# A change to a kernel

A Trainium2 kernel in raw Bass. Each change is traced through the code before it is run; then its result is given, and at the end why.

## The inputs

From the reference program:

~~~python
D_MODEL = 1024
BATCH = 1
SEQ = 128
DEPTH = 2
DEC_BATCH = 1
DEC_SEQ = 512
PAST_LEN = 128
GRID_W = 64
Q_BLOCK = 128
HEAD_DIM = 64
ROPE_BASE = 10000.0
EPS = 1e-6
NEG_INF = -1e30
A_HEADS = 4
A_QK = 32
A_V = 64
B_HEADS = 4
B_KV = 2
WINDOW = 128
C_HEADS = 4
C_KV = 2
D_HEADS = 4
D_Q_LORA = 256
D_KV_LORA = 128
D_NOPE = 64
D_ROPE = 32
D_V = 64
D_QK = D_NOPE + D_ROPE
N_BRANCH = 4
BRANCH_W = 256
PEER_HEADS = 8
PEER_KEYS = 128
PEER_EXPERTS = PEER_KEYS * PEER_KEYS
PEER_QDIM = 256
PEER_HALF = PEER_QDIM // 2
PEER_TOPK = 16
PEER_CHUNK = 128
IN_SIZES = (A_HEADS * 2 * A_QK, A_HEADS * 2 * A_QK, A_HEADS * A_V,
            B_HEADS * HEAD_DIM, B_KV * HEAD_DIM, B_KV * HEAD_DIM,
            C_HEADS * HEAD_DIM, C_KV * HEAD_DIM, C_KV * HEAD_DIM,
            D_Q_LORA, D_KV_LORA, D_ROPE, N_BRANCH * D_MODEL)
IN_COLS = sum(IN_SIZES)
kernel_name = 'hybrid_diffusion_prefix_trunk_step'
~~~

The reference program's inputs, by name, type and shape:

~~~text
x_prompt: float32 [1, 128, 1024]
x_sample: float32 [1, 512, 1024]
c: float32 [1, 1024]
cache_a_k: float32 [1, 2, 128, 4, 2, 32]
cache_a_v: float32 [1, 2, 128, 4, 64]
cache_b_k: float32 [1, 2, 128, 2, 64]
cache_b_v: float32 [1, 2, 128, 2, 64]
cache_c_k: float32 [1, 2, 128, 2, 64]
cache_c_v: float32 [1, 2, 128, 2, 64]
cache_d_ckv: float32 [1, 2, 128, 128]
cache_d_krope: float32 [1, 2, 128, 32]
c_ctx: float32 [1024]
ada_w: float32 [2, 1024, 6144]
ada_b: float32 [2, 6144]
norm1_g: float32 [2, 1024]
norm2_g: float32 [2, 1024]
w_in: float32 [2, 1024, 6304]
a_lam: float32 [2, 4, 32]
a_qk_g: float32 [2, 2, 32]
a_subln_g: float32 [2, 64]
b_sink: float32 [2, 4]
b_qk_g: float32 [2, 2, 64]
c_qk_g: float32 [2, 2, 64]
d_qnorm_g: float32 [2, 256]
d_kvnorm_g: float32 [2, 128]
w_d_qb: float32 [2, 256, 384]
w_d_kvb: float32 [2, 128, 512]
d_qk_g: float32 [2, 2, 96]
w_branch: float32 [2, 4, 256, 1024]
w_out: float32 [2, 1024, 1024]
peer_wq: float32 [2, 1024, 2048]
peer_subkeys: float32 [2, 8, 2, 128, 128]
peer_u: float32 [2, 16384, 1024]
peer_v: float32 [2, 16384, 1024]
~~~

## The kernel

This version passes the check below. Parts that the changes do not touch are left out, as marked.

~~~python
import math
from contextlib import ExitStack
import numpy as np
import concourse.bass as bass
from concourse import mybir
F32 = mybir.dt.float32
U32 = mybir.dt.uint32
ALU = mybir.AluOpType
ACT = mybir.ActivationFunctionType
AX = mybir.AxisListType
P = 128
D = 1024
DC = D // P
DEPTH = 2
LAT, CTX, PAST = 512, 128, 128
TOK = LAT + CTX
KEYS = LAT + PAST + CTX
NEWK = LAT + PAST
TILES = TOK // P
KTILES = KEYS // P
EPS = 1e-6
NEG = -1e30
LOWEST = -3.0e38
A_QK, HD, D_QK, D_NOPE, D_ROPE = 32, 64, 96, 64, 32
HEADS = 4
SCALE = {"A": A_QK ** -0.5, "B": HD ** -0.5, "C": HD ** -0.5, "D": D_QK ** -0.5}
PH, PK, TOPK = 8, 128, 16
SUB = 2 * PH
E1 = PK
RING = 4
SLOT = 1280
N_ADA, N_FM, N_V, N_GATE, N_WOUT, N_WQ = 48, 14, 4, 32, 8, 16
B_FM = N_ADA
B_V = B_FM + N_FM
B_DQ = B_V + N_V
B_KV = B_DQ + 1
B_GATE = B_KV + 1
B_WOUT = B_GATE + N_GATE
B_WQ = B_WOUT + N_WOUT
BLOCKS = B_WQ + N_WQ
assert BLOCKS % RING == 0 and B_GATE % RING == 0
PER_SLOT = BLOCKS // RING
G_ADAB, G_N1, G_N2 = 0, 96, 112
G_AQ, G_AK, G_BQ, G_BK, G_CQ, G_CK = range(128, 134)
G_QA, G_CKV, G_DQ, G_DK, G_SUB = 134, 136, 137, 138, 139
G_LAM, G_SINK, G_LINIT, G_LREST = 140, 268, 272, 273
G_ALL = 274
C_ONES, C_G32, C_G64, C_RA, C_RB, C_RD, C_ID, C_PREV, C_NEXT, C_IOTA, C_SEL = [P * i for i in range(11)]
C_I16 = P * 11
C_EPS = C_I16 + 16
C_ALL = C_EPS + 1
TRIG = 6 * LAT
class Arena:
    def __init__(self, tensor, start, size):
        self.tensor, self.at, self.end = tensor, start, size
    def take(self, *dims):
        n = int(np.prod(dims))
        ap = self.tensor[:, self.at:self.at + n]
        self.at += n
        assert self.at <= self.end, (self.at, self.end)
        if len(dims) == 2:
            ap = ap.rearrange("p (a b) -> p a b", a=dims[0])
        if len(dims) == 3:
            ap = ap.rearrange("p (a b c) -> p a b c", a=dims[0], b=dims[1])
        return ap
def build(nc, xT, csT, consts, trig, vecs, ada, wfm, wv, wdq, wkv, wgate, wout, wq, subk, uT, vtab,
          cache_k, cache_kr, cache_v, yT, st_k, st_kr, st_v):
    gates = nc.dram_tensor("gates_by_expert", (E1, P, TOK), F32, kind="Internal").ap()
# ... lines 69 to 71 left out
    NI = len(items)
    ROPED = {"aq", "ak", "bq", "bk", "cq", "ck", "dq", "dk"}
    norm_no = {n: i for i, n in enumerate(n for n in range(NI) if items[n] not in (("qa", 0), ("kr", 0)))}
    rope_no = {n: i for i, n in enumerate(n for n in range(NI) if items[n][0] in ROPED)}
    NN, NR = len(norm_no), len(rope_no)
# ... lines 77 to 80 left out
    NU, NM = len(units), len(maps)
    NBAR = 8
    with ExitStack() as ctx:
        def sb(name, shape, dt=F32):
            return ctx.enter_context(nc.sbuf_tensor(name, shape, dt))
        def sem(name):
            return ctx.enter_context(nc.semaphore(name))
        XT = sb("XT", [P, DC, TOK])
        HT = sb("HT", [P, DC, TOK])
        WR = sb("WR", [P, RING, SLOT])
        CN = sb("CN", [P, C_ALL])
        GN = sb("GN", [P, G_ALL])
        MD = sb("MD", [P, 96])
        CS = sb("CS", [P, 16])
        SM = sb("SM", [P, 160])
        IDLE = sb("IDLE", [P, 64])
        AF = 37500
        AR = sb("AR", [P, AF])
        PS = ctx.enter_context(nc.psum_tensor("PS", [P, 8, 512], F32))
        PF = PS[:, :, :].rearrange("p a b -> p (a b)")
        def bank(b, n=512, parts=P):
            return PF[0:parts, 512 * b:512 * b + n]
# ... lines 103 to 111 left out
        MD4 = MD[:, :].rearrange("p (w c g) -> p w c g", w=6, c=DC)
        SC = SM[:, 0:32].rearrange("p (n c g) -> p n c g", n=2, c=DC)
        LAMP, LAMS, LAME, NLAM, GSUB = SM[:, 32:96], SM[:, 96:98], SM[:, 98:100], SM[:, 100:101], SM[:, 101:102]
        MX, NM_, SU, RC, ES = (SM[:, 104 + 8 * i:112 + 8 * i] for i in range(5))
        a = Arena(AR, 0, AF)
        KT = a.take(5, KEYS)
        KR = a.take(KEYS)
        DK = a.take(HEADS, KEYS)
        QT = a.take(6, TOK)
        DQ = a.take(HEADS, TOK)
        QA = a.take(2, TOK)
        VT = a.take(KTILES, 512)
        VD = a.take(KTILES, 256)
        shared = a.at
        q_ = Arena(AR, shared, AF)
        TG = q_.take(6, LAT)
        YB, SQ, YN = q_.take(2, KEYS), q_.take(2, KEYS), q_.take(2, LAT)
        STD, RST = q_.take(2, KEYS), q_.take(KEYS)
        SQX, T1, T2 = q_.take(TOK), q_.take(2, LAT), q_.take(LAT)
        t_ = Arena(AR, shared, AF)
        OUT = t_.take(8, TOK)
        heads_end = t_.at
        PB = t_.take(3, 2, 640)
        PT = t_.take(2, 640)
        u_ = Arena(AR, heads_end, AF)
        HSQ, HSTD, HRS = u_.take(2, TOK), u_.take(2, TOK), u_.take(2, TOK)
        g_ = Arena(AR, 0, shared)
        YS, SG, GM = g_.take(DC, TOK), g_.take(2, TOK), g_.take(2, TOK)
        n_ = Arena(AR, 0, AF)
        NSQ, NSTD, NRS = n_.take(DC, TOK), n_.take(TOK), n_.take(TOK)
        p_ = Arena(AR, 0, AF)
        PQ, SK = p_.take(SUB, TOK), p_.take(SUB, PK)
        V1, I1, I1F = p_.take(SUB, TOPK), p_.take(SUB, TOPK), p_.take(SUB, TOPK)
        CV, CI, CM, CE = p_.take(PH, TOPK), p_.take(PH, TOPK), p_.take(PH, TOPK), p_.take(PH, TOPK)
        CA, CB, CAF, CBF = p_.take(PH, TOPK), p_.take(PH, TOPK), p_.take(PH, TOPK), p_.take(PH, TOPK)
        EW = p_.take(3, P)
        EWT = p_.take(3, P)
        CSUM, CRC = p_.take(PH), p_.take(PH)
        HOT = p_.take(2, 8, P)
        GB = p_.take(P, P)
        S1, S2 = p_.take(SUB * PK), p_.take(SUB * PK)
        d_ = Arena(AR, 0, AF)
        UB, VB, GT, HB, AC = d_.take(4, D), d_.take(8, D), d_.take(8, TOK), d_.take(8, TOK), d_.take(DC, TOK)
        bar = sem("phase_ends")
        c_in, l_in, x_in = sem("consts_in"), sem("layer_in"), sem("x_in")
        w_in = [sem(f"weights_in{k}") for k in range(RING)]
        w_used = sem("weights_used")
        cs_ready, mod_copied, lam_sum, lam_exp = sem("cs_ready"), sem("mod_copied"), sem("lam_sum"), sem("lam_exp")
        cs_sig = sem("cs_sig")
        sq_ready, ss_ready, std_ready = sem("norm_squares"), sem("norm_sums"), sem("norm_std")
        pj_ready, y_ready, qs_ready, qstd_ready = sem("proj_ready"), sem("raw_ready"), sem("head_sums"), sem("head_std")
        yn_ready, rot_ready, t1_ready, rope_done = sem("normed"), sem("rotated"), sem("cos_part"), sem("rope_done")
        v_out = sem("v_out")
        st_out = sem("states_out")
        s_ready, nm_ready, exp_done, p_ready = sem("scores"), sem("neg_max"), sem("exp_done"), sem("probs")
        t_ready, pt_ready, pv_done, o_done = sem("probs_turned"), sem("probs_t_out"), sem("pv_done"), sem("heads_out")
        sub_sq, sub_ss, sub_std = sem("sub_squares"), sem("sub_sums"), sem("sub_std")
        g_ready, sg_ready, gm_free = sem("gate_ready"), sem("sigmoid_ready"), sem("gated")
        wo_done, q_done = sem("residual_added"), sem("peer_q_out")
        sc_ready, s_evac, cm_ready, ce_ready, tk_ready = (sem(n) for n in (
            "sub_scores", "sub_scores_out", "chosen_minus_max", "chosen_exp", "choice_ready"))
        tr_ready, ewt_ready, hot_ready, gmm_done, g_evac, gd_out = (sem(n) for n in (
            "choice_turned", "choice_t_out", "one_hots", "gates_spread", "gates_copied", "gates_stored"))
        u_in = [sem(f"u_in{k}") for k in range(4)]
        v_in, g_in = [sem(f"v_in{k}") for k in range(2)], [sem(f"g_in{k}") for k in range(2)]
        u_used, ge_done, h_ready, o_ready, ac_done = (sem(n) for n in (
            "u_used", "gelu_done", "gated_gelu", "expert_sums", "expert_sums_added"))
        y_out = sem("y_out")
        idle_cells = iter(range(64))
        def settled(eng):
            n = next(idle_cells)
            cell = IDLE[:, n:n + 1]
            if eng.engine == nc.vector.engine:
                nc.vector.memset(cell, 0.0)
            elif eng.engine == nc.scalar.engine:
                nc.scalar.copy(cell, eps)
            elif eng.engine == nc.gpsimd.engine:
                nc.gpsimd.tensor_tensor(cell, eps, eps, ALU.mult)
            else:
                nc.tensor.matmul(bank(7)[:, 508:510], ident, iota[:, 0:2], start=True, stop=True)
        def phase_end(eng, l, n):
            eng.drain().then_inc(bar, 1)
            eng.wait_ge(bar, l * (4 * NBAR) + 4 * (n + 1))
            settled(eng)
        def qcols(t):
            return slice(P * t, P * t + P)
        block = ctx.enter_context(nc.Block())
        @block.sync
        def _(sp):
            sp.dma_start(CN[:, :], consts).then_inc(c_in, 16)
            sp.dma_start(CS[:, :], csT).then_inc(c_in, 16)
            sp.dma_start(XT[:, :, :], xT).then_inc(x_in, 16)
            def load(l, n, dst, src):
                sp.wait_ge(w_used, l * BLOCKS + (n + 1))
                sp.dma_start(dst, src).then_inc(w_in[n % RING], 16)
            with sp.Fori(0, DEPTH) as l:
                sp.wait_ge(bar, l * (4 * NBAR))
                sp.dma_start(GN[:, :], vecs[l]).then_inc(l_in, 16)
                with sp.Fori(0, N_ADA // RING) as i:
                    for k in range(RING):
                        sp.wait_ge(w_used, l * BLOCKS + i * RING + (k + 1))
                        sp.dma_start(WR[:, k, 0:D], ada[l, i * RING + k]).then_inc(w_in[k], 16)
                sp.wait_ge(bar, l * (4 * NBAR) + 4)
                sp.dma_start(TG[:, :, :], trig).then_inc(l_in, 16)
                sp.dma_start(KT[:, :, LAT:NEWK], cache_k[l]).then_inc(l_in, 16)
                sp.dma_start(KR[0:D_ROPE, LAT:NEWK], cache_kr[l]).then_inc(l_in, 16)
                sp.dma_start(VT[:, 4, :], cache_v[l]).then_inc(l_in, 16)
                for n in range(N_FM):
                    load(l, B_FM + n, WR[:, (B_FM + n) % RING, 0:D], wfm[l, n])
                for n in range(N_V):
                    load(l, B_V + n, WR[:, (B_V + n) % RING, 0:D], wv[l, n])
                load(l, B_DQ, WR[:, B_DQ % RING, 0:2 * HEADS * D_QK], wdq[l])
                load(l, B_KV, WR[:, B_KV % RING, 0:HEADS * (D_QK + HD)], wkv[l])
                with sp.Fori(0, N_GATE // RING) as i:
                    for k in range(RING):
                        sp.wait_ge(w_used, l * BLOCKS + i * RING + (B_GATE + k + 1))
                        sp.dma_start(WR[:, k, 0:SLOT], wgate[l, i * RING + k]).then_inc(w_in[k], 16)
                for n in range(N_WOUT):
                    load(l, B_WOUT + n, WR[:, (B_WOUT + n) % RING, 0:D], wout[l, n])
                for n in range(N_WQ):
                    if n == RING:
                        sp.wait_ge(bar, l * (4 * NBAR) + 4 * 6)
                        sp.dma_start(SK[:, :, :], subk[l]).then_inc(l_in, 16)
                    load(l, B_WQ + n, WR[:, (B_WQ + n) % RING, 0:D], wq[l, n])
                for t in range(TILES):
                    sp.wait_ge(g_evac, l * (32 * TILES) + 32 * (t + 1) + 2)
                    sp.dma_start(gates[:, :, qcols(t)].rearrange("a b t -> b a t"), GB[:, :, :]).then_inc(gd_out, 16)
                with sp.Fori(0, E1 // 8) as i:
                    for half in range(2):
                        for k in range(4):
                            if half == 0 and k == 0:
                                sp.wait_ge(bar, l * (4 * NBAR) + 4 * 7)
                                sp.wait_ge(gd_out, l * (16 * TILES) + 16 * TILES)
                            sp.wait_ge(u_used, l * E1 + i * 8 + (4 * half + k + 1))
                            sp.dma_start(UB[:, k, :], uT[l, i * 8 + (4 * half + k)]).then_inc(u_in[k], 16)
                            if k == 0:
                                sp.wait_ge(o_ready, l * 256 + i * 16 + (8 * half + 8))
                                sp.dma_start(GT[:, 4 * half:4 * half + 4, :],
                                             gates[bass.ds(i * 8 + 4 * half, 4)].rearrange("a b t -> b a t")
                                             ).then_inc(g_in[half], 16)
                                sp.dma_start(VB[:, 4 * half:4 * half + 4, :],
                                             vtab[l, bass.ds(i * 8 + 4 * half, 4)].rearrange("a b d -> b a d")
                                             ).then_inc(v_in[half], 16)
            sp.wait_ge(bar, DEPTH * 4 * NBAR)
            sp.dma_start(yT, XT[:, :, :]).then_inc(y_out, 16)
            sp.wait_ge(y_out, 16)
            sp.wait_ge(st_out, 48 * DEPTH)
        @block.tensor
        def _(pe):
            for _ in range(RING):
                pe.nop().then_inc(w_used, 1)
            for _ in range(4):
                pe.nop().then_inc(u_used, 1)
            for _ in range(16):
                pe.nop().then_inc(o_ready, 1)
            for _ in range(2):
                pe.nop().then_inc(gmm_done, 1)
            def both(out, lhsT, rhs, start, stop, n=TOK):
                pe.matmul(out(0, 512), lhsT, rhs(0, 512), start=start, stop=stop)
                return pe.matmul(out(512, n), lhsT, rhs(512, n), start=start, stop=stop)
            def cols(base, parts=P):
                return lambda lo, hi: PF[0:parts, base + lo:base + hi]
            def weights(l, n):
                pe.wait_ge(w_in[n % RING], l * (16 * PER_SLOT) + 16 * (n // RING + 1))
                return WR[:, n % RING, :]
            def norm(l, which):
                for c in range(DC):
                    pe.wait_ge(sq_ready, l * (2 * DC) + (which * DC + c + 1))
                    last = both(cols(0), ones, lambda lo, hi: NSQ[:, c, lo:hi], c == 0, c == DC - 1)
                last.then_inc(ss_ready, 1)
            def project(l, n):
                kind, j = items[n]
                base = 1024 * (n % 2)
                if n >= 2:
                    pe.wait_ge(y_ready, l * NI + (n - 1))
                if kind == "dq":
                    w = weights(l, B_DQ)
                    if j == 0:
                        pe.wait_ge(yn_ready, l * NN + (norm_no[at_item["qa", 1]] + 1))
                        pe.wait_ge(v_out, (l + 1) * TILES)
                    for kc in range(2):
                        lhsT = w[:, kc * HEADS * D_QK + j * D_QK:kc * HEADS * D_QK + (j + 1) * D_QK]
                        last = both(cols(base, D_QK), lhsT, lambda lo, hi: QA[:, kc, lo:hi], kc == 0, kc == 1)
                    last.then_inc(w_used if j == HEADS - 1 else pj_ready, 1)
                elif kind == "dk":
                    w = weights(l, B_KV)
                    both(cols(base, D_QK), w[:, j * D_QK:(j + 1) * D_QK], lambda lo, hi: KT[:, 4, lo:hi], True, False, KEYS)
                    both(cols(base, D_QK), sel_kr, lambda lo, hi: KR[0:D_ROPE, lo:hi], False, True, KEYS).then_inc(pj_ready, 1)
                else:
                    w = weights(l, B_FM + n)
                    for c in range(DC):
                        last = both(cols(base), w[:, c * P:(c + 1) * P], lambda lo, hi: HT[:, c, lo:hi], c == 0, c == DC - 1)
                    last.then_inc(w_used, 1)
# ... lines 305 to 318 left out
            def rotate(l, n):
                if n not in rope_no:
                    return
                kind, _ = items[n]
                r = rope_no[n]
                pe.wait_ge(yn_ready, l * NN + (norm_no[n] + 1))
                if r >= 1:
                    pe.wait_ge(rope_done, l * NR + r)
                parts = D_QK if kind in ("dq", "dk") else P
                m = rot32 if kind[0] == "a" else rot96 if kind[0] == "d" else rot64
                pe.matmul(bank(6, LAT, parts), m, YN[0:parts, r % 2, :], start=True, stop=True).then_inc(rot_ready, 1)
            def values(l):
                pe.wait_ge(y_ready, l * NI + N_FM)
                for n in range(N_V):
                    w = weights(l, B_V + n)
                    for t in range(TILES):
                        for cc in range(2):
                            c = 2 * n + cc
                            last = pe.matmul(bank(t if t < 4 else 7), HT[:, c, qcols(t)], w[:, cc * 512:(cc + 1) * 512],
                                             start=c == 0, stop=c == DC - 1)
                    last.then_inc(w_used, 1)
            def d_values(l):
                pe.wait_ge(y_ready, l * NI + NI)
                w = weights(l, B_KV)
                for t in range(KTILES):
                    last = pe.matmul(PF[:, 256 * t:256 * t + 256], KT[:, 4, qcols(t)], w[:, HEADS * D_QK:HEADS * (D_QK + HD)],
                                     start=True, stop=True)
                last.then_inc(w_used, 1)
# ... lines 347 to 355 left out
                        q, k = QT[rows, f // 4, qcols(t)], KT[rows, f // 4, :]
                    elif br == "D":
                        q, k = DQ[0:D_QK, h, qcols(t)], DK[0:D_QK, h, :]
                    else:
                        rows = slice(64 * (h // 2), 64 * (h // 2) + 64)
                        b = 2 if br == "B" else 4
                        q, k = QT[rows, b + h % 2, qcols(t)], KT[rows, 2 if br == "B" else 3, :]
                    at = 1024 * (g % 2)
                    for lo, hi in key_spans(br, t):
                        last = pe.matmul(PF[:, at:at + hi - lo], q, k[:, lo:hi], start=True, stop=True)
                        at += hi - lo
                    last.then_inc(s_ready, 1)
            def turn(l, u):
                br, j, t, hh = units[u]
                pe.wait_ge(p_ready, l * NU + (u + 1))
                if u >= 1:
                    pe.wait_ge(pt_ready, l * NU + u)
                for i in range(len(key_tiles(br, t))):
                    last = pe.transpose(PF[:, 2048 + P * i:2048 + P * i + P], PB[:, u % 3, 0, P * i:P * i + P], ident)
                last.then_inc(t_ready, 1)
            def weigh(l, u):
                br, j, t, hh = units[u]
                h = 2 * j + hh
                pe.wait_ge(pt_ready, l * NU + (u + 1))
                if hh == 0 and u >= 4:
                    pe.wait_ge(o_done, l * (NU // 2) + (u // 2 - 1))
                v = {"A": lambda kt: VT[:, kt, 64 * h:64 * h + 64],
                     "B": lambda kt: VT[:, kt, 256 + 64 * (h // 2):320 + 64 * (h // 2)],
                     "C": lambda kt: VT[:, kt, 384 + 64 * (h // 2):448 + 64 * (h // 2)],
                     "D": lambda kt: VD[:, kt, 64 * h:64 * h + 64]}[br]
                tiles = key_tiles(br, t)
                out = PF[64 * hh:64 * hh + 64, 3072 + 512 * (u // 2 % 2):3072 + 512 * (u // 2 % 2) + P]
                for i, kt in enumerate(tiles):
                    last = pe.matmul(out, v(kt), PT[:, u % 2, P * i:P * i + P], start=i == 0, stop=i == len(tiles) - 1)
                last.then_inc(pv_done, 1)
            pe.wait_ge(c_in, 32)
            pe.wait_ge(cs_ready, 1)
            with pe.Fori(0, DEPTH) as l:
                norm(l, 0)
                with pe.Fori(0, N_ADA // RING) as i:
                    for k in range(RING):
                        pe.wait_ge(w_in[k], l * (16 * PER_SLOT) + i * 16 + 16)
                        if k == 0:
                            pe.wait_ge(mod_copied, l * (N_ADA // RING) + i)
                        for c in range(DC):
                            last = pe.matmul(bank(7, 8)[:, 2 * k:2 * k + 2], WR[:, k, c * P:(c + 1) * P], CS[:, 2 * c:2 * c + 2],
                                             start=c == 0, stop=c == DC - 1)
                        last.then_inc(w_used, 1)
                phase_end(pe, l, 0)
                pe.wait_ge(l_in, l * 96 + 80)
                for s in range(NI + 2):
                    if s == N_FM:
                        values(l)
                    if s < NI:
                        if items[s] == ("dk", 0):
                            pe.wait_ge(yn_ready, l * NN + (norm_no[at_item["ckv", 0]] + 1))
                        project(l, s)
                    if 1 <= s <= NI:
                        head_sums(l, s - 1)
                    if s >= 2:
                        rotate(l, s - 2)
                d_values(l)
                phase_end(pe, l, 1)
                for s in range(NU + 3):
                    if s < NU:
                        scores(l, s)
                    if 2 <= s < NU + 2:
                        turn(l, s - 2)
                    if s >= 3:
                        weigh(l, s - 3)
                phase_end(pe, l, 2)
                for j in range(2):
                    pe.wait_ge(sub_sq, l * 2 + (j + 1))
                    both(cols(1024 * j), grp64, lambda lo, hi: HSQ[:, j, lo:hi], True, True).then_inc(sub_ss, 1)
                phase_end(pe, l, 3)
                with pe.Fori(0, DC) as i:
                    for k in range(4):
                        pe.wait_ge(w_in[k], l * (16 * PER_SLOT) + i * 16 + 16 * (B_GATE // RING + 1))
                        pe.wait_ge(gm_free, l * N_GATE + i * 4 + (k + 1))
                        for c in range(DC):
                            last = both(cols(1024 * (k % 2)), WR[:, k, c * P:(c + 1) * P], lambda lo, hi: HT[:, c, lo:hi],
                                        c == 0, c == DC - 1)
                        last.then_inc(g_ready, 1)
                        for e in range(2):
                            last = both(cols(2048 + 1024 * (k % 2)), WR[:, k, D + e * P:D + (e + 1) * P],
                                        lambda lo, hi: OUT[:, 2 * k + e, lo:hi], e == 0, e == 1)
                        last.then_inc(w_used, 1)
# ... lines 443 to 464 left out
                def sub_scores(t):
                    if t >= 1:
                        pe.wait_ge(s_evac, l * TILES + t)
                    for b in range(SUB):
                        last = pe.matmul(PF[:, P * b:P * b + P], PQ[:, b, qcols(t)], SK[:, b, :], start=True, stop=True)
                    last.then_inc(sc_ready, 1)
                sub_scores(0)
                for t in range(TILES):
                    pe.wait_ge(tk_ready, l * TILES + (t + 1))
                    for i in range(3):
                        last = pe.transpose(PF[:, 2048 + P * i:2048 + P * i + P], EW[:, i, :], ident)
                    last.then_inc(tr_ready, 1)
                    if t + 1 < TILES:
                        sub_scores(t + 1)
                    with pe.Fori(0, 16) as i:
                        for b in range(2):
                            pe.wait_ge(hot_ready, l * (32 * TILES) + i * 2 + (32 * t + b + 1))
                            pe.wait_ge(g_evac, l * (32 * TILES) + i * 2 + (32 * t + b + 1))
                            for k in range(4):
                                last = pe.matmul(bank(5 + b)[:, P * k:P * k + P], HOT[:, b, 2 * k, :], HOT[:, b, 2 * k + 1, :],
                                                 start=True, stop=True)
                            last.then_inc(gmm_done, 1)
                phase_end(pe, l, 6)
                with pe.Fori(0, E1 // 8) as i:
                    for k in range(8):
                        pe.wait_ge(u_in[k % 4], l * (16 * E1 // 4) + i * 32 + (16 * (k // 4) + 16))
                        pe.wait_ge(ge_done, l * E1 + i * 8 + (k + 1))
                        for c in range(DC):
                            last = both(cols(1024 * (k % 2)), UB[:, k % 4, c * P:(c + 1) * P], lambda lo, hi: HT[:, c, lo:hi],
                                        c == 0, c == DC - 1)
                        last.then_inc(u_used, 1)
                    for half in range(2):
                        pe.wait_ge(v_in[half], l * (16 * E1 // 8) + i * 16 + 16)
                        pe.wait_ge(h_ready, l * E1 + i * 8 + (4 * half + 4))
                        for d in range(DC):
                            pe.wait_ge(ac_done, l * 256 + i * 16 + (8 * half + d + 1))
                            for k in range(4):
                                e = 4 * half + k
                                last = both(cols(2048 + 1024 * (d % 2)), VB[:, e, d * P:(d + 1) * P],
                                            lambda lo, hi: HB[:, e, lo:hi], k == 0, k == 3)
                            last.then_inc(o_ready, 1)
                phase_end(pe, l, 7)
        @block.scalar
        def _(act):
            for _ in range(2):
                act.nop().then_inc(ge_done, 1)
                act.nop().then_inc(g_evac, 1)
            act.wait_ge(c_in, 32)
            nc.scalar.activation(SM[:, 144:160], CS[:, :], ACT.Sigmoid).then_inc(cs_sig, 1)
            act.wait_ge(x_in, 16)
            def norm(l, which):
                for c in range(DC):
                    nc.scalar.activation(NSQ[:, c, :], XT[:, c, :], ACT.Square).then_inc(sq_ready, 1)
                act.wait_ge(ss_ready, l * 2 + (which + 1))
                nc.scalar.activation(NSTD, PF[:, 0:TOK], ACT.Sqrt, bias=eps, scale=1.0 / D).then_inc(std_ready, 1)
            def used(l, n):
                act.wait_ge(w_used, l * BLOCKS + (RING + n + 1))
            def raw(l, n):
                kind, j = items[n]
                base = 1024 * (n % 2)
                if n < N_FM or (kind, j) == ("dq", HEADS - 1):
                    used(l, B_FM + n if n < N_FM else B_DQ)
                else:
                    act.wait_ge(pj_ready, l * (2 * HEADS - 1) + (j + 1 if kind == "dq" else HEADS + j))
                if kind == "kr":
                    nc.scalar.copy(KR[0:D_ROPE, 0:LAT], PF[0:D_ROPE, base:base + LAT])
                    nc.scalar.copy(KR[0:D_ROPE, NEWK:KEYS], PF[0:D_ROPE, base + LAT:base + TOK]).then_inc(y_ready, 1)
                    return
                if (kind, j) == ("qa", 0):
                    nc.scalar.copy(QA[:, 0, :], PF[:, base:base + TOK])
                    nc.scalar.activation(SQX, PF[:, base:base + TOK], ACT.Square).then_inc(y_ready, 1)
                    return
                before = [m for m in norm_no if m <= n - 2]
                if before:
                    act.wait_ge(yn_ready, l * NN + (norm_no[before[-1]] + 1))
                parts, w = (D_QK if kind in ("dq", "dk") else P), (KEYS if kind == "dk" else TOK)
                nc.scalar.copy(YB[0:parts, n % 2, 0:w], PF[0:parts, base:base + w])
                nc.scalar.activation(SQ[0:parts, n % 2, 0:w], PF[0:parts, base:base + w], ACT.Square).then_inc(y_ready, 1)
            def std(l, n):
                if n not in norm_no:
                    return
                kind, _ = items[n]
                act.wait_ge(qs_ready, l * NN + (norm_no[n] + 1))
                parts, w = (D_QK if kind in ("dq", "dk") else P), (KEYS if kind == "dk" else TOK)
                size = {"a": A_QK, "b": HD, "c": HD, "d": D_QK}[kind[0]] if kind not in ("qa", "ckv") else \
                    {"qa": 256, "ckv": 128}[kind]
                size = {"qa": 256, "ckv": 128}.get(kind, size)
                nc.scalar.activation(STD[0:parts, n % 2, 0:w], PF[0:parts, 2048:2048 + w], ACT.Sqrt, bias=eps[0:parts],
                                     scale=1.0 / size).then_inc(qstd_ready, 1)
# ... lines 554 to 566 left out
            def turned(l, u):
                br, j, t, hh = units[u]
                act.wait_ge(t_ready, l * NU + (u + 1))
                if u >= 2:
                    act.wait_ge(pv_done, l * NU + (u - 1))
                n = P * len(key_tiles(br, t))
                nc.scalar.copy(PT[:, u % 2, 0:n], PF[:, 2048:2048 + n]).then_inc(pt_ready, 1)
            def heads(l, g):
                br, j, t, _ = units[2 * g]
                act.wait_ge(pv_done, l * NU + (2 * g + 2))
                nc.scalar.copy(OUT[:, 2 * "ABCD".index(br) + j, qcols(t)], bank(6 + g % 2, P)).then_inc(o_done, 1)
            with act.Fori(0, DEPTH) as l:
                norm(l, 0)
                act.wait_ge(lam_sum, l + 1)
# ... lines 581 to 616 left out
                        act.wait_ge(g_ready, l * N_GATE + i * 4 + (k + 1))
                        act.wait_ge(gm_free, l * N_GATE + i * 4 + (k + 1))
                        nc.scalar.activation(SG[:, k % 2, :], PF[:, 1024 * (k % 2):1024 * (k % 2) + TOK],
                                             ACT.Sigmoid).then_inc(sg_ready, 1)
                phase_end(act, l, 4)
                norm(l, 1)
                phase_end(act, l, 5)
                for n in range(N_WQ):
                    act.wait_ge(w_used, l * BLOCKS + (RING + B_WQ + n + 1))
                    nc.scalar.copy(PQ[:, n, :], PF[:, 1024 * (n % 4):1024 * (n % 4) + TOK]).then_inc(q_done, 1)
                def sub_scores_out(t):
                    act.wait_ge(sc_ready, l * TILES + (t + 1))
                    if t >= 1:
                        act.wait_ge(tk_ready, l * TILES + t)
                    nc.scalar.copy(S1, PF[:, 0:2048]).then_inc(s_evac, 1)
                sub_scores_out(0)
                for t in range(TILES):
                    act.wait_ge(cm_ready, l * TILES + (t + 1))
                    nc.scalar.activation(CE, CM, ACT.Exp).then_inc(ce_ready, 1)
                    act.wait_ge(tr_ready, l * TILES + (t + 1))
                    nc.scalar.copy(EWT.rearrange("p a b -> p (a b)"), PF[:, 2048:2048 + 3 * P]).then_inc(ewt_ready, 1)
                    if t + 1 < TILES:
                        sub_scores_out(t + 1)
                    if t >= 1:
                        act.wait_ge(gd_out, l * (16 * TILES) + 16 * t)
                    with act.Fori(0, 16) as i:
                        for b in range(2):
                            act.wait_ge(gmm_done, l * (32 * TILES) + i * 2 + (32 * t + b + 3))
                            nc.scalar.copy(GB[:, :, bass.ds(i * 8 + 4 * b, 4)],
                                           bank(5 + b).rearrange("p (t e) -> p e t", t=4)).then_inc(g_evac, 1)
                act.wait_ge(gd_out, l * (16 * TILES) + 16 * TILES)
                settled(act)
                phase_end(act, l, 6)
                with act.Fori(0, E1 // 8) as i:
                    for k in range(8):
                        act.wait_ge(u_used, l * E1 + i * 8 + (k + 5))
                        if k % 4 == 0:
                            act.wait_ge(o_ready, l * 256 + i * 16 + (2 * k + 8))
                        nc.scalar.activation(HB[:, k, :], PF[:, 1024 * (k % 2):1024 * (k % 2) + TOK],
                                             ACT.Gelu).then_inc(ge_done, 1)
                phase_end(act, l, 7)
        @block.vector
        def _(dve):
            for _ in range(2):
                dve.nop().then_inc(gm_free, 1)
                dve.nop().then_inc(ac_done, 1)
            dve.wait_ge(c_in, 32)
            dve.wait_ge(cs_sig, 1)
            nc.vector.tensor_tensor(CS[:, :], CS[:, :], SM[:, 144:160], ALU.mult).then_inc(cs_ready, 1)
            dve.wait_ge(x_in, 16)
            def norm(l, which):
                dve.wait_ge(std_ready, l * 2 + (which + 1))
                nc.vector.reciprocal(NRS, NSTD)
                dve.drain()
                for c in range(DC):
                    nc.vector.tensor_tensor(HT[:, c, :], XT[:, c, :], NRS, ALU.mult)
                dve.drain()
                for c in range(DC):
                    for g, span in enumerate((slice(0, LAT), slice(LAT, TOK))):
                        nc.vector.tensor_scalar(HT[:, c, span], HT[:, c, span], SC[:, which, c, g:g + 1],
                                                MD4[:, 3 * which, c, g:g + 1], ALU.mult, ALU.add)
            def target(kind, j):
                return {"aq": lambda: QT[:, j, :], "bq": lambda: QT[:, 2 + j, :], "cq": lambda: QT[:, 4 + j, :],
                        "ak": lambda: KT[:, j, :], "bk": lambda: KT[:, 2, :], "ck": lambda: KT[:, 3, :],
                        "ckv": lambda: KT[:, 4, :], "qa": lambda: QA[:, j, :],
                        "dq": lambda: DQ[0:D_QK, j, :], "dk": lambda: DK[0:D_QK, j, :]}[kind]()
            def head_norm(l, n):
                if n not in norm_no:
                    return
                kind, j = items[n]
                parts, w = (D_QK if kind in ("dq", "dk") else P), (KEYS if kind == "dk" else TOK)
                gcol = {"aq": G_AQ, "ak": G_AK, "bq": G_BQ, "bk": G_BK, "cq": G_CQ, "ck": G_CK, "qa": G_QA + 1,
                        "ckv": G_CKV, "dq": G_DQ, "dk": G_DK}[kind]
                gain = GN[0:parts, gcol:gcol + 1]
                dest = target(kind, j)
                dve.wait_ge(qstd_ready, l * NN + (norm_no[n] + 1))
                nc.vector.reciprocal(RST[0:parts, 0:w], STD[0:parts, n % 2, 0:w])
                dve.drain()
                if kind == "qa":
                    nc.vector.scalar_tensor_tensor(QA[:, 0, :], QA[:, 0, :], GN[:, G_QA:G_QA + 1], RST[:, 0:TOK], ALU.mult, ALU.mult)
                lat = YN[0:parts, rope_no[n] % 2, :] if n in rope_no else dest[:, 0:LAT]
                nc.vector.scalar_tensor_tensor(lat, YB[0:parts, n % 2, 0:LAT], gain, RST[0:parts, 0:LAT], ALU.mult, ALU.mult)
                rest = dest[:, NEWK:KEYS] if kind in ("ak", "bk", "ck", "ckv") else dest[:, LAT:w]
                nc.vector.scalar_tensor_tensor(rest, YB[0:parts, n % 2, LAT:w], gain, RST[0:parts, LAT:w], ALU.mult, ALU.mult)
                dve.drain().then_inc(yn_ready, 1)
            def rope(l, n):
                if n not in rope_no:
                    return
                kind, j = items[n]
                r = rope_no[n]
                parts = D_QK if kind in ("dq", "dk") else P
                tab = {"a": 0, "b": 1, "c": 1, "d": 2}[kind[0]]
                dve.wait_ge(rot_ready, l * NR + (r + 1))
                nc.vector.tensor_tensor(T2[0:parts, :], bank(6, LAT, parts), TG[0:parts, 2 * tab + 1, :], ALU.mult)
                dve.drain()
                dve.wait_ge(t1_ready, l * NR + (r + 1))
                nc.vector.tensor_tensor(target(kind, j)[:, 0:LAT], T1[0:parts, r % 2, :], T2[0:parts, :], ALU.add).then_inc(rope_done, 1)
# ... lines 714 to 757 left out
            def top16(values, indices, scores, spare, n):
# ... lines 759 to 770 left out
                dve.drain()
            with dve.Fori(0, DEPTH) as l:
                dve.wait_ge(l_in, l * 96 + 16)
                lam = GN[:, G_LAM:G_LAM + 4 * A_QK].rearrange("p (i s k) -> p i s k", i=2, s=2)
# ... lines 775 to 782 left out
                nc.vector.tensor_tensor(NLAM, NLAM, GN[:, G_LINIT:G_LINIT + 1], ALU.subtract)
                with dve.Fori(0, N_ADA // RING) as i:
                    dve.wait_ge(w_used, l * BLOCKS + i * RING + 2 * RING)
                    nc.vector.tensor_copy(MD[:, bass.ds(i * 8, 8)], bank(7, 8)).then_inc(mod_copied, 1)
                dve.drain()
                nc.vector.tensor_tensor(MD[:, :], MD[:, :], GN[:, G_ADAB:G_ADAB + 96], ALU.add)
# ... lines 789 to 861 left out
                        nc.vector.tensor_tensor(m2, m1, F4[:, :, side, :].unsqueeze(2).broadcast_to(all4), ALU.mult)
                        dve.drain()
                        nc.vector.reduce_sum(EW[:, side, :].rearrange("p (h k) -> p h k", h=PH), m2, AX.X)
                        dve.drain()
                    dve.wait_ge(ce_ready, l * TILES + (t + 1))
                    nc.vector.reduce_sum(CSUM, CE, AX.X)
                    dve.drain()
                    nc.vector.reciprocal(CRC, CSUM)
                    dve.drain()
                    nc.vector.tensor_tensor(EW[:, 2, :].rearrange("p (h k) -> p h k", h=PH), CE,
                                            CRC.unsqueeze(2).broadcast_to([P, PH, TOPK]), ALU.mult)
                    dve.drain().then_inc(tk_ready, 1)
                    dve.wait_ge(ewt_ready, l * TILES + (t + 1))
                    settled(dve)
                    with dve.Fori(0, 16) as i:
                        for b in range(2):
                            dve.wait_ge(gmm_done, l * (32 * TILES) + i * 2 + (32 * t + b + 1))
                            for k in range(4):
                                tok = bass.ds(i * 8 + (4 * b + k), 1)
                                nc.vector.tensor_scalar(HOT[:, b, 2 * k, :], iota, EWT[:, 1, tok], None, ALU.is_equal)
                                last = nc.vector.tensor_scalar(HOT[:, b, 2 * k + 1, :], iota, EWT[:, 0, tok], EWT[:, 2, tok],
                                                               ALU.is_equal, ALU.mult)
                            last.then_inc(hot_ready, 1)
                phase_end(dve, l, 6)
                nc.vector.memset(AC.rearrange("p a b -> p (a b)"), 0.0)
                with dve.Fori(0, E1 // 8) as i:
                    for k in range(8):
                        dve.wait_ge(ge_done, l * E1 + i * 8 + (k + 3))
                        if k % 4 == 0:
                            dve.wait_ge(g_in[k // 4], l * (16 * E1 // 8) + i * 16 + 16)
                        nc.vector.tensor_tensor(HB[:, k, :], HB[:, k, :], GT[:, k, :], ALU.mult).then_inc(h_ready, 1)
                    for half in range(2):
                        dve.drain()
                        for d in range(DC):
                            dve.wait_ge(o_ready, l * 256 + i * 16 + (16 + 8 * half + d + 1))
                            nc.vector.tensor_tensor(AC[:, d, :], AC[:, d, :], PF[:, 2048 + 1024 * (d % 2):2048 + 1024 * (d % 2) + TOK],
                                                    ALU.add).then_inc(ac_done, 1)
                dve.drain()
                for c in range(DC):
                    for g, (lo, hi) in enumerate(((0, LAT), (LAT, TOK))):
                        nc.vector.scalar_tensor_tensor(XT[:, c, lo:hi], AC[:, c, lo:hi], MD4[:, 5, c, g:g + 1],
                                                       XT[:, c, lo:hi], ALU.mult, ALU.add)
                phase_end(dve, l, 7)
        @block.gpsimd
        def _(pool):
            pool.wait_ge(c_in, 32)
            with pool.Fori(0, DEPTH) as l:
                phase_end(pool, l, 0)
                pool.wait_ge(l_in, l * 96 + 80)
                for n, r in rope_no.items():
                    kind, _ = items[n]
                    parts = D_QK if kind in ("dq", "dk") else P
                    tab = {"a": 0, "b": 1, "c": 1, "d": 2}[kind[0]]
                    pool.wait_ge(yn_ready, l * NN + (norm_no[n] + 1))
                    if r >= 2:
                        pool.wait_ge(rope_done, l * NR + (r - 1))
                    nc.gpsimd.tensor_tensor(T1[0:parts, r % 2, :], YN[0:parts, r % 2, :], TG[0:parts, 2 * tab, :],
                                            ALU.mult).then_inc(t1_ready, 1)
                for n in range(1, NBAR):
                    phase_end(pool, l, n)
def key_spans(br, t):
    if t == TILES - 1:
        return [(NEWK, KEYS)]
    if br == "B":
        return [(LAT, NEWK), (P * max(0, t - 1), P * min(4, t + 2))]
    return [(0, LAT), (LAT, NEWK)]
def key_tiles(br, t):
    return [k for lo, hi in key_spans(br, t) for k in range(lo // P, hi // P)]
def make_consts():
    c = np.zeros((P, C_ALL), np.float32)
    i = np.arange(P)
    c[:, C_ONES:C_ONES + P] = 1
    c[:, C_G32:C_G32 + P] = i[:, None] // 32 == i[None] // 32
    c[:, C_G64:C_G64 + P] = i[:, None] // 64 == i[None] // 64
    def rotation(at, size, start, end):
        q = size // 4
        for head in range(start, end, size):
            for half in range(2):
                for r in range(q):
                    x0, x1 = head + half * 2 * q + r, head + half * 2 * q + q + r
                    c[x1, at + x0] = -1
                    c[x0, at + x1] = 1
    rotation(C_RA, A_QK, 0, P)
    rotation(C_RB, HD, 0, P)
    rotation(C_RD, D_ROPE, D_NOPE, D_QK)
    c[:, C_ID:C_ID + P] = np.eye(P)
    c[:, C_PREV:C_PREV + P] = np.where(i[None] >= i[:, None], 0, NEG)
    c[:, C_NEXT:C_NEXT + P] = np.where(i[None] <= i[:, None], 0, NEG)
    c[:, C_IOTA:C_IOTA + P] = i[None]
# ... lines 951 to 969 left out
def blocks_of(w):
    k, n = w.shape
    return np.ascontiguousarray(w.reshape(k // P, P, n // P, P).transpose(2, 1, 0, 3)).reshape(n // P, P, k)
def kernel(**inputs):
# ... lines 974 to 976 left out
    L = DEPTH
    def chunked(v):
        return v.reshape(DC, P).T
# ... lines 980 to 986 left out
    for l in range(L):
# ... lines 988 to 1009 left out
        for c, (name, i, n) in {G_AQ: ("a_qk_g", 0, 4), G_AK: ("a_qk_g", 1, 4), G_BQ: ("b_qk_g", 0, 2), G_BK: ("b_qk_g", 1, 2),
                                G_CQ: ("c_qk_g", 0, 2), G_CK: ("c_qk_g", 1, 2)}.items():
            vec[:, c] = np.tile(x[name][l, i], n)
# ... lines 1013 to 1016 left out
        vec[:, G_SUB] = np.tile(x["a_subln_g"][l], 2)
# ... lines 1018 to 1022 left out
    def keys_of(name, blocks):
        k = x[name][0].reshape(L, PAST, blocks, P)
        return k.transpose(0, 3, 2, 1)
# ... lines 1026 to 1039 left out
    for name, a in ins.items():
        arrays[f"in_{name}"] = a = np.ascontiguousarray(a)
        args[name] = nc.dram_tensor(f"in_{name}", a.shape, mybir.dt.from_np(a.dtype), kind="ExternalInput").ap()
    for name, shape in outs.items():
        args[name] = nc.dram_tensor(f"out_{name}", shape, F32, kind="ExternalOutput").ap()
# ... lines 1045 to 1048 left out
    def keys(blocks, *shape):
        return sk[:, :, blocks].transpose(0, 3, 2, 1).reshape((1, L, CTX) + shape)
# ... lines 1051 to 1056 left out
~~~

## The check

Each version is built for the chip and then run in the instruction-level simulator with its race detector on. The run must end, and the outputs must be finite and agree with the reference within bounds. A version can fail by a data race, a semaphore race, a deadlock, NaN or inf, wrong values, a read of memory that it has not written, or a refusal by the build. The simulator fills memory that was never written with NaN and refuses most reads of bytes that still belong to an earlier tile.

## Change 1, to the kernel above

~~~diff
--- before.py
+++ after.py
@@ -152,7 +152,7 @@
         S1, S2 = p_.take(SUB * PK), p_.take(SUB * PK)
         d_ = Arena(AR, 0, AF)
         UB, VB, GT, HB, AC = d_.take(4, D), d_.take(8, D), d_.take(8, TOK), d_.take(8, TOK), d_.take(DC, TOK)
-        bar = sem("phase_ends")
+        bar, layer_free = sem("phase_ends"), sem("layer_free")
         c_in, l_in, x_in = sem("consts_in"), sem("layer_in"), sem("x_in")
         w_in = [sem(f"weights_in{k}") for k in range(RING)]
         w_used = sem("weights_used")
@@ -205,7 +205,7 @@
                 sp.wait_ge(w_used, l * BLOCKS + (n + 1))
                 sp.dma_start(dst, src).then_inc(w_in[n % RING], 16)
             with sp.Fori(0, DEPTH) as l:
-                sp.wait_ge(bar, l * (4 * NBAR))
+                sp.wait_ge(layer_free, l + 1)
                 sp.dma_start(GN[:, :], vecs[l]).then_inc(l_in, 16)
                 with sp.Fori(0, N_ADA // RING) as i:
                     for k in range(RING):
@@ -252,7 +252,7 @@
                                 sp.dma_start(VB[:, 4 * half:4 * half + 4, :],
                                              vtab[l, bass.ds(i * 8 + 4 * half, 4)].rearrange("a b d -> b a d")
                                              ).then_inc(v_in[half], 16)
-            sp.wait_ge(bar, DEPTH * 4 * NBAR)
+            sp.wait_ge(layer_free, DEPTH + 1)
             sp.dma_start(yT, XT[:, :, :]).then_inc(y_out, 16)
             sp.wait_ge(y_out, 16)
             sp.wait_ge(st_out, 48 * DEPTH)
@@ -396,7 +396,7 @@
                     for k in range(RING):
                         pe.wait_ge(w_in[k], l * (16 * PER_SLOT) + i * 16 + 16)
                         if k == 0:
-                            pe.wait_ge(mod_copied, l * (N_ADA // RING) + i)
+                            pe.wait_ge(mod_copied, l * (N_ADA // RING) + i + 1)
                         for c in range(DC):
                             last = pe.matmul(bank(7, 8)[:, 2 * k:2 * k + 2], WR[:, k, c * P:(c + 1) * P], CS[:, 2 * c:2 * c + 2],
                                              start=c == 0, stop=c == DC - 1)
@@ -657,6 +657,8 @@
                 phase_end(act, l, 7)
         @block.vector
         def _(dve):
+            dve.nop().then_inc(mod_copied, 1)
+            dve.nop().then_inc(layer_free, 1)
             for _ in range(2):
                 dve.nop().then_inc(gm_free, 1)
                 dve.nop().then_inc(ac_done, 1)
@@ -902,6 +904,7 @@
                         nc.vector.scalar_tensor_tensor(XT[:, c, lo:hi], AC[:, c, lo:hi], MD4[:, 5, c, g:g + 1],
                                                        XT[:, c, lo:hi], ALU.mult, ALU.add)
                 phase_end(dve, l, 7)
+                dve.drain().then_inc(layer_free, 1)
         @block.gpsimd
         def _(pool):
             pool.wait_ge(c_in, 32)
~~~

### Trace

1. Hunks in order.
 - The semaphore `layer_free` is allocated beside `bar`.
 - SP at loop top: `wait_ge(bar, l*32)` becomes `wait_ge(layer_free, l + 1)`, ahead of the GN load.
 - SP tail: `wait_ge(bar, 64)` becomes `wait_ge(layer_free, 3)`, ahead of the read of XT into yT.
 - PE in the ada loop: the `mod_copied` threshold gains 1, guarding PSUM bank 7 columns 0:8.
 - DVE prologue: one nop increments `mod_copied`, one increments `layer_free`.
 - DVE loop end: `dve.drain().then_inc(layer_free, 1)` follows `phase_end(dve, l, 7)`.

2. `layer_free` values. The nop gives 1. The end of l=0 gives 2 and the end of l=1 gives 3. SP waits for 1, 2, then 3 at the tail. Every threshold is reachable, and each value comes from one particular increment. All increments come from DVE, the nop first in its stream and the drains a whole layer apart. Could the nop let SP through at l=1? No: the threshold is 2, so the drain is needed.

3. Is anything lost when SP stops waiting for all four engines? `phase_end(dve, 0, 7)` executes `eng.drain().then_inc(bar, 1)`, then `eng.wait_ge(bar, 0*32 + 4*8)`, which is 32. PE, ACT, DVE and Pool each add 8 per layer, so 32 requires all four drains of phase 7. Only after that wait does DVE reach `settled` and the new drain. The GN load at l=1 therefore follows every layer-0 reader of GN through DVE. The Trainium skill's page on PSUM states that a drain waits for the engine to go fully idle, so an increment on it is a usable completion signal, unlike one on a trailing nop. The new per-layer signal is on the drain.

4. SP tail. The final XT write is the `scalar_tensor_tensor` into `XT[:, c, lo:hi]`; next comes phase 7 with its drain and the wait for 64, then the drain raising `layer_free` to 3. The yT read is ordered after that write. ACT reads XT only in its norms, before its own phase 7 drain. Closed by `sp.wait_ge(layer_free, DEPTH + 1)`.

5. Can SP and DVE wait on each other? At l=0 DVE issues the nops before `dve.wait_ge(c_in, 32)`, and SP issues consts and csT before its loop. SP passes with 1 and loads GN, so `l_in` reaches 16 and DVE proceeds. At l=1 DVE raises `layer_free` to 2 before `wait_ge(l_in, 96 + 16)`. The layer-0 total for `l_in` is 6 loads x 16 = 96, all consumed by then. No cycle appears.

6. `mod_copied` by hand. PE at l=0, i=0 waits for 1, which is the nop. There is nothing in bank 7 to preserve, and the former threshold was 0. At i=1 it waits for 2, nop plus copy 0. At i=6 it waits for 7, nop plus copies 0 to 5. At i=11 it waits for 12, copies 0 to 10. At l=1, i=0 it waits for 13, nop plus twelve copies; at i=11 it waits for 24. The final value is 25. Each wait still demands exactly the preceding copy, so the matmul into `bank(7, 8)` never overlaps a DVE read of the bank.

7. Does the opposite direction still move? Copy i waits for `w_used` at `l*80 + 4*i + 8`. PE's four prologue nops plus 4(i+1) matmul increments reach 4i+8. Copy 11 needs 52, and 4+48=52. PE at i+1 waits for the copy of i, which depends only on trips up to i. No deadlock.

8. Could the nop increment stand for a copy? This nop is a sequencer instruction and signals no engine completion, but here it represents no data: it is the first credit. The copies increment on `tensor_copy` itself, behind both `l_in` and `w_used` waits, so a copy cannot increment before the nop. Another waiter on `mod_copied` would now be off by one; none stands in the printed lines. The left-out spans cannot be checked for one.

9. SP's remaining bar waits. After the GN and ada loads it waits for `l*32 + 4`, then l*32+24 and l*32+28. Dropping the 32 wait does not let it run ahead: `layer_free` of 2 implies bar of at least 32, and 36 needs phase 0 of layer 1 from all four. The TG, KT and VT loads into AR stay behind that wait. The ada loads stay behind both `layer_free` and `w_used`.

10. Resources. One semaphore joins a list below the 256 on the core, of which some are reserved. `idle_cells` is not drawn on further, since the new drain calls no `settled`. No tile, bank or operand changes.

11. Weighing. The shifted thresholds match the added credit in every trip, and the layer signal carries the full barrier with it. The riskiest access is the layer-1 overwrite of GN, closed by DVE's wait for bar 32 ahead of the drain that raises `layer_free` to 2. A pass is forecast; the small doubt lies in the lines left out.

Verdict before the run: it passes the check (chance of passing: 95 in 100).

### Result

The version passed the check.

## Why change 1 passed

A near version failed with a semaphore race:

~~~text
SemaphoreRace: Pool (I-9658) increments semaphore 100:phase_ends from 4 to 5 and is not ordered after SP (I-9848)'s wait for it >= 4, which can be met by Activation (I-4422) (incremented it to 2), DVE (I-6122) (incremented it to 3), PE (I-738) (incremented it to 4) and also by DVE (I-6122) (incremented it to 3), PE (I-738) (incremented it to 4) and this update: on hardware the wait may pass after either.
~~~

From that version to this one (the hunks that bear on the fault; 4 others are left out):

~~~diff
--- before.py
+++ after.py
@@ -153,5 +153,5 @@
         d_ = Arena(AR, 0, AF)
         UB, VB, GT, HB, AC = d_.take(4, D), d_.take(8, D), d_.take(8, TOK), d_.take(8, TOK), d_.take(DC, TOK)
-        bar = sem("phase_ends")
+        bar, layer_free = sem("phase_ends"), sem("layer_free")
         c_in, l_in, x_in = sem("consts_in"), sem("layer_in"), sem("x_in")
         w_in = [sem(f"weights_in{k}") for k in range(RING)]
@@ -192,5 +192,5 @@
         def phase_end(eng, l, n):
             eng.drain().then_inc(bar, 1)
-            eng.wait_ge(bar, l * (4 * NBAR) + 4 * (n + 2))
+            eng.wait_ge(bar, l * (4 * NBAR) + 4 * (n + 1))
             settled(eng)
         def qcols(t):
@@ -206,5 +206,5 @@
                 sp.dma_start(dst, src).then_inc(w_in[n % RING], 16)
             with sp.Fori(0, DEPTH) as l:
-                sp.wait_ge(bar, l * (4 * NBAR) + 4)
+                sp.wait_ge(layer_free, l + 1)
                 sp.dma_start(GN[:, :], vecs[l]).then_inc(l_in, 16)
                 with sp.Fori(0, N_ADA // RING) as i:
@@ -259,5 +259,4 @@
         @block.tensor
         def _(pe):
-            pe.nop().then_inc(bar, 1)
             for _ in range(RING):
                 pe.nop().then_inc(w_used, 1)
@@ -508,5 +507,4 @@
         @block.scalar
         def _(act):
-            act.nop().then_inc(bar, 1)
             for _ in range(2):
                 act.nop().then_inc(ge_done, 1)
@@ -660,6 +658,6 @@
         @block.vector
         def _(dve):
-            dve.nop().then_inc(bar, 1)
             dve.nop().then_inc(mod_copied, 1)
+            dve.nop().then_inc(layer_free, 1)
             for _ in range(2):
                 dve.nop().then_inc(gm_free, 1)
@@ -907,7 +905,7 @@
                                                        XT[:, c, lo:hi], ALU.mult, ALU.add)
                 phase_end(dve, l, 7)
+                dve.drain().then_inc(layer_free, 1)
         @block.gpsimd
         def _(pool):
-            pool.nop().then_inc(bar, 1)
             pool.wait_ge(c_in, 32)
             with pool.Fori(0, DEPTH) as l:
~~~

The easiest place to break was the gate at the top of SP's loop, once it needed an initial credit. `layer_free` has one incrementing engine: DVE's nop makes 1, and the drains after `phase_end(dve, l, 7)` make 2 and 3. `sp.wait_ge(layer_free, l + 1)` can therefore be met by only one set of increments. Each drain follows DVE's wait for bar 32 or 64, so it carries the whole barrier.

The near version put the credit on `bar`: four engines each ran `nop().then_inc(bar, 1)`, and SP waited for 4. Pool then waited only for `c_in` before its phase 0 drain, and SP feeds `c_in` before that gate. Two Pool increments plus DVE's and PE's also make 4, without Activation's. The message names these two sets, leaving out the increment to 1, which must be Pool's first and belongs to both; that Pool (I-9658) is the phase 0 drain is likely.

In the passing version `bar` has no nops. Four is reached only by one drain per engine, because `eng.wait_ge(bar, l * (4 * NBAR) + 4 * (n + 1))` bars a second increment until all have arrived. The deciding rule is the message's: a wait must not be satisfiable by different increments when the later one is ordered neither after the wait nor after the increments that the wait counted. The ambiguous wait guarded only the first GN load, so harm to data there looks unlikely (not run on a chip).

The trace in hindsight. Steps 2 and 3 decided it: one engine feeds `layer_free`, and bar 32 needs all four drains. Step 7 is false where it says copy i waits at "`l*80 + 4*i + 8`": BLOCKS is 48+14+4+1+1+32+8+16 = 124, so the term is l*124. Its l=0 figures, 4i+8 and 52, hold. Step 4's "ACT reads XT only in its norms" and step 8's search for another `mod_copied` waiter rested partly on left-out lines. The result settles for the simulator that no such waiter broke the run, and that GN, XT and bank 7 raised no race there.

To carry over. When a wait gets an initial credit, check whether one engine can add both its credit and its next increment before the wait passes; with several incrementing engines that makes the count ambiguous unless the next increment is ordered after those that the wait counts, while one in-order incrementer keeps it unique.
